# A change to a kernel

A Trainium2 kernel in Tile for eight cores. Each change is traced through the code before it is run; then its result is given, and at the end why.

## The inputs

From the reference program:

~~~python
D_MODEL = 2048
BATCH = 1
SEQ = 1024
DEPTH = 1
DEC_BATCH = 1
DEC_SEQ = 512
PAST_LEN = 128
MIX_WIDTH = D_MODEL
HEAD_DIM = 128
ATTN_WIDTH = MIX_WIDTH // 2
N_HEADS = ATTN_WIDTH // HEAD_DIM
N_KV = 2
GROUP = N_HEADS // N_KV
KV_WIDTH = N_KV * HEAD_DIM
WINDOW = 128
BLOCK = 128
ROPE_THETA = 10000.0
GMLP_WIDTH = MIX_WIDTH - ATTN_WIDTH
GMLP_HEAD_DIM = 128
N_GMLP_HEADS = GMLP_WIDTH // GMLP_HEAD_DIM
CHUNK = 128
PLE_DIM = 256
EPS = 1e-6
IN_SPLITS = (
    ATTN_WIDTH,
    ATTN_WIDTH + KV_WIDTH,
    ATTN_WIDTH + 2 * KV_WIDTH,
    2 * ATTN_WIDTH + 2 * KV_WIDTH,
    2 * ATTN_WIDTH + 2 * KV_WIDTH + GMLP_WIDTH,
    2 * ATTN_WIDTH + 2 * KV_WIDTH + 2 * GMLP_WIDTH,
)
IN_WIDTH = 2 * ATTN_WIDTH + 2 * KV_WIDTH + 3 * GMLP_WIDTH
kernel_name = "hymba_window_gqa_gmlp_sandwich_ple_encoder"
_drawn_inputs = setup_float32
def setup_float32(seed: int = 0) -> dict:
    key = jax.random.key(0)
    ks = jax.random.split(key, 16)
    f = jnp.float32
    nrm = jax.random.normal
    return {
        "x_prompt": nrm(ks[0], (BATCH, SEQ, D_MODEL), f),
        "x_sample": nrm(ks[1], (DEC_BATCH, DEC_SEQ, D_MODEL), f),
        "p_prompt": nrm(ks[2], (DEPTH, BATCH, SEQ, PLE_DIM), f),
        "p_sample": nrm(ks[3], (DEPTH, DEC_BATCH, DEC_SEQ, PLE_DIM), f),
        "pre_norm_g": 1.0 + 0.05 * nrm(ks[4], (DEPTH, D_MODEL), f),
        "w_in": nrm(ks[5], (DEPTH, D_MODEL, IN_WIDTH), f) * D_MODEL ** -0.5,
        "attn_sink": 0.5 * nrm(ks[6], (DEPTH, N_HEADS), f),
        "gmlp_ln_g": 1.0 + 0.05 * nrm(ks[7], (DEPTH, GMLP_WIDTH), f),
        "gmlp_ln_b": 0.02 * nrm(ks[8], (DEPTH, GMLP_WIDTH), f),
        "gmlp_ws": nrm(ks[9], (DEPTH, N_GMLP_HEADS, CHUNK, CHUNK), f) * CHUNK ** -0.5,
        "gmlp_bs": 1.0 + 0.05 * nrm(ks[10], (DEPTH, N_GMLP_HEADS, CHUNK), f),
        "w_out": nrm(ks[11], (DEPTH, MIX_WIDTH, D_MODEL), f) * MIX_WIDTH ** -0.5,
        "post_norm_g": 1.0 + 0.05 * nrm(ks[12], (DEPTH, D_MODEL), f),
        "w_pe": nrm(ks[13], (DEPTH, PLE_DIM, D_MODEL), f) * PLE_DIM ** -0.5,
        "w_pg": nrm(ks[14], (DEPTH, D_MODEL, D_MODEL), f) * D_MODEL ** -0.5,
    }
def setup_float32(seed=0):
    import zlib
    import numpy as np
    out = dict(_drawn_inputs(seed))
    spreads = {}
    factors = {'attn_sink': 8.0, 'gmlp_ln_b': 6.411}
    for name, (base, spread) in spreads.items():
        noise = np.random.default_rng([zlib.crc32(name.encode()), seed]).standard_normal(out[name].shape)
        drawn = base * np.exp(spread * noise) if base else spread * noise
        out[name] = __import__('jax').numpy.asarray(drawn.astype(out[name].dtype))
    for name, factor in factors.items():
        out[name] = (out[name] * factor).astype(out[name].dtype)
    return out
def setup_inputs():
    return {k: jnp.asarray(v).astype(jnp.bfloat16) for k, v in setup_float32(0).items()}
~~~

## The kernel

This version passes the check below.

~~~python
import numpy as np
import ml_dtypes
import concourse.bass as bass
from concourse import mybir
from concourse.masks import make_identity
from concourse.libnrt import ArmIdentity, get_dma_mask_from_physical
BF = mybir.dt.bfloat16
F32 = mybir.dt.float32
ACT = mybir.ActivationFunctionType
ALU = mybir.AluOpType
POOL = mybir.EngineType.Pool
SP = mybir.EngineType.SP
EPS = 1e-6
P = 128
TG = ("core_a", "core_b")
ALL = [list(range(8))]
def input_shard_spec():
    return {
        "x_prompt": (None, TG, "hbm"),
        "x_sample": (None, TG, "hbm"),
        "p_prompt": (None, None, TG, None),
        "p_sample": (None, None, TG, None),
        "pre_norm_g": (None, "hbm"),
        "attn_sink": (None, "hbm"),
        "gmlp_ln_g": (None, "hbm"),
        "gmlp_ln_b": (None, "hbm"),
        "gmlp_ws": (None, "hbm", None, None),
        "gmlp_bs": (None, "hbm", None),
        "w_out": (None, None, "hbm"),
        "post_norm_g": (None, "hbm"),
        "w_pe": (None, None, "hbm"),
        "w_pg": (None, None, "hbm"),
    }
def _rank_to_arm(arm):
    base = int(arm) - int(arm) % 8
    return {ArmIdentity(base + k, n=512).logical % 8: base + k for k in range(8)}
def _mask(src_arm, dst_arm):
    return get_dma_mask_from_physical(src_arm % 128, dst_arm % 128)
def _send(tc, cc, items_by_sem):
    for arm in tc.SwitchCoreId([POOL]):
        by_rank = _rank_to_arm(arm)
        r = arm.logical % 8
        for sem, items in items_by_sem:
            for dst, src, t in items(r):
                cc.remote_dma(
                    dst,
                    src,
                    remote_sem=sem,
                    pid=by_rank[t] % 8,
                    routing_id=arm.pa.rid,
                    dma_engine_mask=_mask(int(arm), by_rank[t]),
                )
def _exchange(tc, cc, sem, items, acquire, send=True, more=()):
    for arm in tc.SwitchCoreId([POOL]):
        by_rank = _rank_to_arm(arm)
        r = arm.logical % 8
        if send:
            for dst, src, t in items(r):
                cc.remote_dma(
                    dst,
                    src,
                    remote_sem=sem,
                    pid=by_rank[t] % 8,
                    routing_id=arm.pa.rid,
                    dma_engine_mask=_mask(int(arm), by_rank[t]),
                )
        for sem_, items_, acq in ((sem, items, acquire),) + tuple(more):
            total = sum(
                _mask(by_rank[s], int(arm)).bit_count()
                for s in range(8)
                for (_, _, t) in items_(s)
                if t == r
            )
            if total:
                cc.wait_inc(sem_, total, acquire=acq)
def _tables():
    inv = 1.0 / (10000.0 ** (np.arange(0, 128, 2, dtype=np.float32) / 128))
    rope = np.zeros((4, 128, 2, 384), np.float32)
    mask = np.zeros((4, 128, 3, 384), np.float32)
    q = np.arange(128)[:, None]
    k = np.arange(128)[None, :]
    neg = np.float32(-1e30)
    prev = np.where(k >= q, 0, neg)
    nxt = np.where(k <= q, 0, neg)
    for g in range(4):
        pos = np.concatenate([256 * g + np.arange(256), 128 * g + np.arange(128)]).astype(np.float32)
        ang = inv[:, None] * pos[None, :]
        c, s = np.cos(ang), np.sin(ang)
        rope[g, :64, 0] = c
        rope[g, 64:, 0] = c
        rope[g, :64, 1] = -s
        rope[g, 64:, 1] = s
        mask[g, :, 0, :128] = prev if g > 0 else neg
        mask[g, :, 0, 256:] = nxt
        mask[g, :, 1, :128] = prev
        mask[g, :, 1, 256:] = nxt if g < 3 else neg
        mask[g, :, 2, :128] = prev if g > 0 else neg
        mask[g, :, 2, 256:] = nxt if g < 3 else neg
    bf = ml_dtypes.bfloat16
    return rope.astype(bf), mask.astype(bf)
def kernel(tc, ins, outs):
    nc = tc.nc
    V, S, T, Y, G = nc.vector, nc.scalar, nc.tensor, nc.sync, nc.gpsimd
    R2048 = float(2048 ** 0.5)
    o = tc.keep_in_program_order
    rope_np, mask_np = _tables()
    rope_d = nc.inline_tensor(rope_np, name="rope_tab")
    mask_d = nc.inline_tensor(mask_np, name="mask_tab")
    x_rows = [ins["x_prompt"][0, 0:128], ins["x_prompt"][0, 128:256], ins["x_sample"][0]]
    p_rows = [ins["p_prompt"][0, 0, 0:128], ins["p_prompt"][0, 0, 128:256], ins["p_sample"][0, 0]]
    win_v = ins["w_in"][0]
    from contextlib import ExitStack
    with ExitStack() as es:
        sb = es.enter_context(tc.sbuf_pool(name="sb", bufs=1))
        ps = es.enter_context(tc.psum_pool(name="ps", bufs=4))
        def mm():
            return ps.tile([P, 512], F32, tag="mm", name="mm", bufs=4)
        def at(dt=F32):
            return ps.tile([P, 512 if dt == F32 else 1024], dt, tag="at", name="at", bufs=4)
        grow = sb.tile([8, P], BF, name="grow")
        pid = Y.partition_id()
        j = Y.snap(pid % 2)
        g = Y.snap(pid // 2)
        ident = sb.tile([P, P], BF, name="ident")
        make_identity(nc, ident[:])
        kvall = sb.tile([P, 7, 2, P], BF, name="kvall")
        lnst = sb.tile([P, 6], F32, name="lnst")
        lnrx = sb.tile([P, 6], F32, name="lnrx")
        mixo = sb.tile([P, 8, 384], BF, name="mixo")
        mixr = sb.tile([P, 8, 384], BF, name="mixr")
        yst = [sb.tile([P, 1], F32, name=f"yst{b}") for b in range(3)]
        yrx = [sb.tile([P, 1], F32, name=f"yrx{b}") for b in range(3)]
        x1to = sb.tile([P, 3, 8, P], BF, name="x1to")
        x1tr = sb.tile([P, 3, 8, P], BF, name="x1tr")
        xres = sb.tile([P, 3, 1024], BF, name="xres")
        ssr = sb.tile([P, 3], F32, name="ssr")
        wout = sb.tile([P, 16, 1024], BF, name="wout")
        wpga = sb.tile([P, 8, 1024], BF, name="wpga")
        wpe = sb.tile([P, 2, 1024], BF, name="wpe")
        mhalf = sb.tile([P, 3], F32, name="mhalf")
        V.memset(mhalf[:], -0.5)
        ph1 = ExitStack()
        s1 = ph1.enter_context(tc.sbuf_pool(name="s1", bufs=1))
        win = ph1.enter_context(tc.sbuf_pool(name="win", bufs=3))
        st = ExitStack()
        stp = st.enter_context(tc.sbuf_pool(name="stp", bufs=2))
        xall = stp.tile([P, 3, 1024], BF, name="xall", bufs=1)
        xT = stp.tile([P, 16, 384], BF, name="xT", bufs=1)
        warm = stp.tile([P, 512], BF, name="warm", bufs=1)
        V.memset(warm[:], 0.0)
        ones = stp.tile([P, P], BF, name="ones", bufs=1)
        V.memset(ones[:], 1.0)
        hT = s1.tile([P, 16, 384], BF, name="hT")
        gT = s1.tile([P, 8], F32, name="gT")
        rs = s1.tile([P, 3], F32, name="rs")
        xp_v = ins["x_prompt"][0].rearrange("(b p) n -> p b n", p=P)
        def load_x(lo, hi, eng):
            eng.dma_start(out=xall[:, 0:2, lo:hi], in_=xp_v[:, :, lo:hi])
            eng.dma_start(out=xall[:, 2, lo:hi], in_=x_rows[2][:, lo:hi])
        load_x(0, 256, S)
        o(S.dma_start(out=grow[:], in_=ins["pre_norm_g"][0].rearrange("(k p) -> k p", p=P)))
        def new_win():
            return win.tile([P, 16, 512], BF, name="wch", tag="wch")
        def win_rows(k, step, col, n):
            row = j * 1024 + k * P if k < 8 else (1 - j) * 1024 + (k - 8) * P
            return win_v[bass.ds(row, step * P), bass.ds(col, n)].rearrange("(k p) n -> p k n", p=P)
        def part_win(w, off, k, step):
            return o(Y.dma_start(out=w[:, k:k + step, :], in_=win_rows(k, step, j * 512 + off, 512)))
        def load_win(off, w=None, lo=0, hi=16):
            w = w or new_win()
            for k in range(lo, hi, 4):
                part_win(w, off, k, 4)
            return w
        w_vg = new_win()
        part_win(w_vg, 3584, 0, 2)
        load_x(256, 1024, Y)
        part_win(w_vg, 3584, 2, 2)
        part_win(w_vg, 3584, 4, 4)
        def after(dma, dep):
            tc.add_manual_dep(
                dma.ins, dep.ins.name,
                mybir.DependencyInfo(mybir.DependencyClass.Sync, mybir.DependencyReason.DATA),
                reason="issue order of bulk loads",
            )
        WA = 896
        cols = ((slice(0, WA), bass.ds(j * P, WA)), (slice(WA, 1024), bass.ds((1 - j) * WA, P)))
        def load_rows(dst, w, k, n, row, dep, parts=(0, 1)):
            for c in parts:
                d = Y.dma_start(
                    out=dst[:, k:k + n, cols[c][0]],
                    in_=w[bass.ds(row, n * P), cols[c][1]].rearrange("(k p) n -> p k n", p=P),
                )
                after(d, dep)
        def load_wpg(dst, half, first, last, dep):
            w = ins["w_pg"][0]
            for k, n in ((0, 2), (2, 2), (4, 3)):
                load_rows(dst, w, k, n, half * 1024 + first + k * P, dep, (0,))
            load_rows(dst, w, 0, 7, half * 1024 + first, dep, (1,))
            load_rows(dst, w, 7, 1, half * 1024 + last, dep)
        def load_late(dep):
            for q4, off in enumerate((j * 512, j * 512 + 1024, (1 - j) * 512, (1 - j) * 512 + 1024)):
                for hh in range(2):
                    load_rows(wout, ins["w_out"][0], q4 * 4 + hh * 2, 2, off + hh * 256, dep, (0,))
                load_rows(wout, ins["w_out"][0], q4 * 4, 4, off, dep, (1,))
            load_wpg(wpga, j, j * P, (1 - j) * WA, dep)
            for c in range(2):
                after(Y.dma_start(out=xres[:, 0:2, cols[c][0]], in_=xp_v[:, :, cols[c][1]]), dep)
                after(Y.dma_start(out=xres[:, 2, cols[c][0]], in_=x_rows[2][:, cols[c][1]]), dep)
        with tc.collective(
            replica_groups=ALL,
            shared_outs=[xT[:, 8:16, :], ssr[:], kvall[:], lnrx[:], mixr[:]],
            sems=8,
        ) as cc:
            sem = list(cc.sems)
            pre = s1.tile([P, 1], F32, name="pre")
            o(S.activation(pre[:], mhalf[:, 0:1], ACT.Gelu))
            wps = at()
            for _ in range(6):
                o(T.matmul(wps[:], warm[:, 0:P], warm[:], start=True, stop=True))
            pg = at(BF)
            o(T.transpose(pg[:, 0:8], grow[:], ident[0:8, 0:8]))
            o(V.tensor_scalar(gT[:], pg[:, 0:8], R2048, None, ALU.mult))
            ssq = stp.tile([P, 3], F32, name="ssq", bufs=1)
            vg = s1.tile([P, 3, 512], BF, name="vg")
            pv = [mm() for _ in range(3)]
            last_x = [None]
            def x_tiles(k0, k1):
                for k in range(k0, k1):
                    pt = at(BF)
                    for b in range(3):
                        o(T.transpose(pt[:, b * P:(b + 1) * P], xall[:, b, k * P:(k + 1) * P], ident[:]))
                    if k % 2 == 0:
                        o(V.tensor_scalar(xT[:, k, :], pt[:, 0:384], gT[:, k:k + 1], None, ALU.mult))
                    else:
                        last_x[0] = o(S.mul(xT[:, k, :], pt[:, 0:384], gT[:, k:k + 1]))
            def half_x(lo, hi):
                return lambda r: [(xT[:, 8 + lo:8 + hi, :], xT[:, lo:hi, :], r ^ 1)]
            def vg_pair(kp, blocks=(0, 1, 2)):
                for b in blocks:
                    for k in (2 * kp, 2 * kp + 1):
                        o(T.matmul(pv[b][:], xT[:, k, b * P:(b + 1) * P], w_vg[:, k, :], start=(k == 0), stop=(k == 15)))
            x_tiles(0, 2)
            vg_pair(0, (0, 1))
            x_tiles(2, 6)
            vg_pair(0, (2,))
            _send(tc, cc, [(sem[5], half_x(0, 4))])
            x_tiles(6, 8)
            vg_pair(1)
            _send(tc, cc, [(sem[6], half_x(4, 8))])
            for k in (8, 10, 12, 14):
                d = part_win(w_vg, 3584, k, 2)
                after(d, last_x[0])
            w_u = load_win(2560)
            wkv = s1.tile([P, 16, 2, P], BF, name="wkv")
            for c in range(2):
                for k in (0, 8):
                    o(Y.dma_start(out=wkv[:, k:k + 8, c, :], in_=win_rows(k, 8, j * 128 + 1024 + c * 256, 128)))
            rope = s1.tile([P, 2, 384], BF, name="rope")
            o(Y.dma_start(out=rope[:], in_=rope_d[bass.ds(g, 1)].rearrange("o p c t -> p (o c) t")))
            w_q = load_win(0)
            w_ga = load_win(1536, hi=8)
            for b in range(3):
                junk = stp.tile([P, 1024], BF, name="junk", tag=f"junk{b % 2}", bufs=1)
                if b % 2 == 0:
                    o(S.activation(junk[:], xall[:, b, :], ACT.Square, accum_out=ssq[:, b:b + 1]))
                else:
                    o(V.tensor_tensor_reduce(
                        junk[:], xall[:, b, :], xall[:, b, :], 1.0, 0.0, ALU.mult, ALU.add, ssq[:, b:b + 1],
                    ))
            _exchange(
                tc, cc, sem[7], lambda r: [(ssr[:], ssq[:], r ^ 1)], [ssr[:]],
                more=((sem[5], half_x(0, 4), [xT[:, 8:12, :]]), (sem[6], half_x(4, 8), [xT[:, 12:16, :]])),
            )
            for kp in range(2, 5):
                vg_pair(kp)
            o(V.scalar_tensor_tensor(rs[:], ssq[:], 2048 * EPS, ssr[:], ALU.add, ALU.add))
            o(G.tensor_tensor(rs[:], rs[:], mhalf[:], ALU.pow))
            vg_pair(5)
            prb = at()
            for b in range(3):
                dr = stp.tile([P, P], BF, name="dr", tag="dr", bufs=3)
                o(V.tensor_scalar(dr[:], ident[:], rs[:, b:b + 1], None, ALU.mult))
                o(T.matmul(prb[:, b * P:(b + 1) * P], ones[:], dr[:], start=True, stop=True))
            rsb = stp.tile([P, 384], BF, name="rsb", bufs=1)
            o(S.copy(rsb[:], prb[:, 0:384]))
            vg_pair(6)
            vg_pair(7)
            for q in range(4):
                o(V.tensor_tensor(
                    hT[:, 4 * q:4 * q + 4, :], xT[:, 4 * q:4 * q + 4, :],
                    rsb[:].unsqueeze(1).broadcast_to([P, 4, 384]), ALU.mult,
                ))
            st.close()
            tmp = ph1.enter_context(tc.sbuf_pool(name="tmp", bufs=2, reuse_waits="tile"))
            for b in range(3):
                S.activation(vg[:, b, :], pv[b][:], ACT.Gelu, scale=rs[:, b:b + 1])
                st6 = tmp.tile([P, 6], F32, name="st6", tag="st6")
                V.bn_stats(st6[:], vg[:, b, :])
                V.bn_aggr(lnst[:, 2 * b:2 * b + 2], st6[:])
            _exchange(tc, cc, sem[0], lambda r: [(lnrx[:], lnst[:], r ^ 1)], [lnrx[:]])
            def gemm_t(w, i):
                p = mm()
                for k in range(16):
                    T.matmul(p[:, 0:384], w[:, k, i * P:(i + 1) * P], hT[:, k, :], start=(k == 0), stop=(k == 15))
                return p
            uT = s1.tile([P, 4, 384], BF, name="uT")
            for i in range(4):
                p = gemm_t(w_u, i)
                S.activation(uT[:, i, :], p[:, 0:384], ACT.Gelu)
            last_q = [None]
            def rope_evac(p, dst3):
                sw = tmp.tile([P, 384], BF, name="sw", tag="sw")
                S.copy(sw[0:64, :], p[64:128, 0:384])
                S.copy(sw[64:128, :], p[0:64, 0:384])
                t1 = tmp.tile([P, 384], BF, name="t1", tag="t1")
                V.tensor_tensor(t1[:], p[:, 0:384], rope[:, 0, :], ALU.mult)
                t2 = tmp.tile([P, 384], BF, name="t2", tag="t2")
                V.tensor_tensor(t2[:], sw[:], rope[:, 1, :], ALU.mult)
                for o, lo, hi in dst3:
                    last_q[0] = V.tensor_tensor(o, t1[:, lo:hi], t2[:, lo:hi], ALU.add)
            pk = mm()
            for k in range(16):
                T.matmul(pk[:, 0:384], wkv[:, k, 0, :], hT[:, k, :], start=(k == 0), stop=(k == 15))
            for b, slot in ((0, 1), (1, 2), (2, 5)):
                pvv = at()
                for k in range(16):
                    T.matmul(pvv[:, 0:P], hT[:, k, b * P:(b + 1) * P], wkv[:, k, 1, :], start=(k == 0), stop=(k == 15))
                S.copy(kvall[:, slot, 1, :], pvv[:, 0:P])
            rope_evac(pk, [(kvall[:, s, 0, :], b * P, (b + 1) * P) for b, s in ((0, 1), (1, 2), (2, 5))])
            def halo(r):
                gg_, jj = r // 2, r % 2
                up = ((gg_ + 1) % 4) * 2 + jj
                dn = ((gg_ + 3) % 4) * 2 + jj
                return [
                    (kvall[:, 0], kvall[:, 2], up),
                    (kvall[:, 4], kvall[:, 5], up),
                    (kvall[:, 3], kvall[:, 1], dn),
                    (kvall[:, 6], kvall[:, 5], dn),
                ]
            _exchange(tc, cc, sem[1], halo, [kvall[:, 0], kvall[:, 3:5], kvall[:, 6]])
            after(part_win(w_ga, 1536, 8, 4), last_q[0])
            part_win(w_ga, 1536, 12, 4)
            mask = s1.tile([P, 3, 384], BF, name="mask")
            o(Y.dma_start(out=mask[:], in_=mask_d[bass.ds(g, 1)].rearrange("o p c t -> p (o c) t")))
            lng = s1.tile([P, 512], BF, name="lng")
            lnb = s1.tile([P, 512], BF, name="lnb")
            bsb = s1.tile([P, 4, P], BF, name="bsb")
            sink = s1.tile([P, 4], BF, name="sink")
            o(Y.dma_start(out=lng[:], in_=ins["gmlp_ln_g"][0:1, :].broadcast_to([P, 512])))
            o(Y.dma_start(out=lnb[:], in_=ins["gmlp_ln_b"][0:1, :].broadcast_to([P, 512])))
            o(Y.dma_start(out=bsb[:].rearrange("p h q -> p (h q)"), in_=ins["gmlp_bs"].rearrange("o h q -> o (h q)").broadcast_to([P, 512])))
            o(Y.dma_start(out=sink[:], in_=ins["attn_sink"][0:1, :].broadcast_to([P, 4])))
            wsn = s1.tile([P, 4, P], BF, name="wsn")
            ws_v = ins["gmlp_ws"][0].rearrange("h (r k) (c i) -> c k h r i", k=32, i=32)
            for c in range(4):
                for h in range(0, 4, 2):
                    o(Y.dma_start(
                        out=wsn[32 * c:32 * c + 32, h:h + 2, :].rearrange("k h (r i) -> k h r i", i=32), in_=ws_v[c][:, h:h + 2],
                    ))
            w_gg = load_win(4608)
            for c in range(2):
                o(Y.dma_start(out=wpe[:, :, cols[c][0]], in_=ins["w_pe"][0][:, cols[c][1]].rearrange("(k p) n -> p k n", p=P)))
            qT = s1.tile([P, 4, 384], BF, name="qT")
            for i in range(4):
                p = gemm_t(w_q, i)
                rope_evac(p, [(qT[:, i, :], 0, 384)])
                if i == 0:
                    load_late(last_q[0])
            wsT = s1.tile([P, 4, P], BF, name="wsT")
            V.transpose(wsT[:].rearrange("p h q -> p (h q)"), wsn[:].rearrange("p h q -> p (h q)"))
            vn = s1.tile([P, 3, 512], BF, name="vn")
            lnd = tmp.tile([P, 3], F32, name="lnd")
            lnm = tmp.tile([P, 3], F32, name="lnm")
            lnv = tmp.tile([P, 3], F32, name="lnv")
            mo = lnst[:].rearrange("p (b c) -> p c b", c=2)
            mr = lnrx[:].rearrange("p (b c) -> p c b", c=2)
            V.tensor_tensor(lnm[:], mo[:, 0, :], mr[:, 0, :], ALU.add)
            V.tensor_scalar(lnm[:], lnm[:], 0.5, None, ALU.mult)
            V.tensor_tensor(lnd[:], mo[:, 0, :], mr[:, 0, :], ALU.subtract)
            V.tensor_tensor(lnd[:], lnd[:], lnd[:], ALU.mult)
            V.tensor_tensor(lnv[:], mo[:, 1, :], mr[:, 1, :], ALU.add)
            V.scalar_tensor_tensor(lnv[:], lnd[:], 0.5, lnv[:], ALU.mult, ALU.add)
            V.tensor_scalar(lnv[:], lnv[:], 2 * EPS, None, ALU.add)
            G.tensor_tensor(lnv[:], lnv[:], mhalf[:], ALU.pow)
            for b in range(3):
                V.tensor_scalar(vn[:, b, :], vg[:, b, :], lnm[:, b:b + 1], lnv[:, b:b + 1], ALU.subtract, ALU.mult)
                V.scalar_tensor_tensor(vn[:, b, :], vn[:, b, :], float(2 ** 0.5), lng[:], ALU.mult, ALU.mult)
                V.tensor_tensor(vn[:, b, :], vn[:, b, :], lnb[:], ALU.add)
            sinkf = s1.tile([P, 4], F32, name="sinkf")
            nsink = s1.tile([P, 4], F32, name="nsink")
            V.tensor_copy(sinkf[:], sink[:])
            V.tensor_scalar(nsink[:], sink[:], -1.0, None, ALU.mult)
            scale = float(128 ** -0.5)
            gaT = s1.tile([P, 4, 384], BF, name="gaT")
            ugT = s1.tile([P, 4, 384], BF, name="ugT")
            def gate_evac(p, dst):
                th = tmp.tile([P, 384], BF, name="th", tag="th")
                S.activation(th[:], p[:, 0:384], ACT.Tanh, scale=0.5)
                V.scalar_tensor_tensor(dst, th[:], 1.0, p[:, 0:384], ALU.add, ALU.mult)
            slots = ((0, 1, 2), (1, 2, 3), (4, 5, 6))
            def attend(b):
                nm = tmp.tile([P, 4], F32, name="nm", tag="nm")
                sm_ = tmp.tile([P, 4], F32, name="sm", tag="sm")
                es_ = tmp.tile([P, 4], F32, name="es", tag="es")
                pr = tmp.tile([P, 4, 384], BF, name="pr", tag="pr")
                for h in range(4):
                    sc = at()
                    T.matmul(
                        sc[:, 0:384], qT[:, h, b * P:(b + 1) * P],
                        kvall[:, slots[b][0]:slots[b][0] + 3, 0, :], start=True, stop=True,
                    )
                    sm = tmp.tile([P, 384], F32, name="smk", tag="smk")
                    mx = tmp.tile([P, 1], F32, name="mx", tag="mx", bufs=4)
                    V.tensor_tensor_reduce(sm[:], sc[:, 0:384], mask[:, b, :], 1.0, -3.0e38, ALU.add, ALU.max, mx[:])
                    V.tensor_scalar(nm[:, h:h + 1], mx[:], -scale, nsink[:, h:h + 1], ALU.mult, ALU.min)
                    S.activation(pr[:, h, :], sm[:], ACT.Exp, bias=nm[:, h:h + 1], scale=scale, accum_out=sm_[:, h:h + 1])
                V.tensor_tensor(es_[:], nm[:], sinkf[:], ALU.add)
                S.activation(es_[:], es_[:], ACT.Exp)
                V.tensor_tensor(sm_[:], sm_[:], es_[:], ALU.add)
                V.reciprocal(sm_[:], sm_[:])
                po = at()
                for h in range(4):
                    dg = tmp.tile([P, P], BF, name="dg", tag="dg")
                    V.tensor_scalar(dg[:], ident[:], sm_[:, h:h + 1], 0.5, ALU.mult, ALU.mult)
                    pt = at()
                    for kb in range(3):
                        T.matmul(pt[:, kb * P:(kb + 1) * P], pr[:, h, kb * P:(kb + 1) * P], dg[:], start=True, stop=True)
                    pT_ = tmp.tile([P, 384], BF, name="pT_", tag="pT_")
                    S.copy(pT_[:], pt[:, 0:384])
                    for kb in range(3):
                        T.matmul(
                            po[:, h * P:(h + 1) * P], kvall[:, slots[b][kb], 1, :], pT_[:, kb * P:(kb + 1) * P],
                            start=(kb == 0), stop=(kb == 2),
                        )
                return po
            def gate_attn(b, po):
                V.tensor_tensor(
                    mixo[:, 0:4, b * P:(b + 1) * P], po[:].rearrange("p (h q) -> p h q", h=4),
                    gaT[:, :, b * P:(b + 1) * P], ALU.mult,
                )
            oTs = []
            for i in range(4):
                if i < 3:
                    po = attend(i)
                    oT = tmp.tile([P, 512], BF, name="oT", tag="oT", bufs=3)
                    V.tensor_copy(oT[:], po[:])
                    oTs.append(oT)
                gate_evac(gemm_t(w_ga, i), gaT[:, i, :])
            for b in range(3):
                gate_attn(b, oTs[b])
            _exchange(tc, cc, sem[2], lambda r: [(mixr[:, 0:4], mixo[:, 0:4], r ^ 1)], [mixr[:, 0:4]])
            for i in range(4):
                gt = tmp.tile([P, 384], BF, name="gt", tag="gt")
                gate_evac(gemm_t(w_gg, i), gt[:])
                V.scalar_tensor_tensor(ugT[:, i, :], gt[:], 0.5, uT[:, i, :], ALU.mult, ALU.mult)
                pm = at()
                for b in range(3):
                    T.matmul(pm[:, b * P:(b + 1) * P], vn[:, b, i * P:(i + 1) * P], wsT[:, i, :], start=True, stop=True)
                mx_ = tmp.tile([P, 3, P], BF, name="mixt", tag="mixt")
                V.tensor_tensor(
                    mx_[:], pm[:, 0:384].rearrange("p (b q) -> p b q", b=3),
                    bsb[:, i:i + 1, :].broadcast_to([P, 3, P]), ALU.add,
                )
                last_q[0] = V.tensor_tensor(mixo[:, 4 + i, :], mx_[:].rearrange("p b q -> p (b q)"), ugT[:, i, :], ALU.mult)
                if i % 2 == 1:
                    lo = 4 + i - 1
                    _exchange(
                        tc, cc, sem[3 + i // 2],
                        lambda r, lo=lo: [(mixr[:, lo:lo + 2], mixo[:, lo:lo + 2], r ^ 1)], [mixr[:, lo:lo + 2]],
                    )
        ph1.close()
        s2 = es.enter_context(tc.sbuf_pool(name="s2", bufs=1, reuse_waits="tile"))
        t2p = es.enter_context(tc.sbuf_pool(name="t2p", bufs=2, reuse_waits="tile"))
        wpgb = s2.tile([P, 8, 1024], BF, name="wpgb")
        gather = s2.tile([P, 8 * 3072], BF, name="gather")
        x1 = s2.tile([P, 3, 1024], BF, name="x1")
        pgbc = s2.tile([P, 1024], BF, name="pgbc")
        peh = s2.tile([P, 3, 1024], BF, name="peh")
        ptok = s2.tile([P, 2, 384], BF, name="ptok")
        pT = s2.tile([P, 2, 384], BF, name="pT")
        for c in range(4):
            for kk in range(2):
                for src, lo, hi in ((ins["p_prompt"][0, 0], 0, 256), (ins["p_sample"][0, 0], 256, 384)):
                    Y.dma_start(
                        out=ptok[32 * c:32 * c + 32, kk, lo:hi].rearrange("k (r i) -> k r i", i=32),
                        in_=src.rearrange("(r k) (a c i) -> a c k r i", k=32, c=4, i=32)[kk][c],
                    )
        for kk in range(2):
            V.transpose(pT[:, kk, :], ptok[:, kk, :])
        for c in range(2):
            Y.dma_start(out=pgbc[:, cols[c][0]], in_=ins["post_norm_g"][0:1, cols[c][1]].broadcast_to([P, WA if c == 0 else P]))
        load_wpg(wpgb, 1 - j, (1 - j) * P, j * WA, last_q[0])
        pieces = [
            (0, 0, 512), (0, 512, 384), (1, 0, 256), (2, 0, 512), (2, 512, 384),
            (1, 256, 384), (1, 640, 256), (0, WA, 128), (1, WA, 128), (2, WA, 128),
        ]
        n_p = len(pieces)
        slot = []
        off = 0
        for b, c0, w in pieces:
            slot.append([gather[:, off + r * w:off + (r + 1) * w] for r in range(8)] + [gather[:, off:off + 8 * w], gather[:, off + w:off + 8 * w]])
            off += 8 * w
        with tc.collective(
            replica_groups=ALL, shared_outs=[x1tr[:]] + [t[:] for t in yrx] + [x[9] for x in slot], sems=n_p + 7, stream="out",
        ) as c2:
            sem2 = list(c2.sems)
            def y_local(b):
                pp = [mm(), mm()]
                for c in range(2):
                    for k in range(8):
                        T.matmul(pp[c][:], mixo[:, k, b * P:(b + 1) * P], wout[:, k, c * 512:(c + 1) * 512], start=(k == 0), stop=False)
                return pp
            def y_remote(b, pp):
                for c in range(2):
                    for k in range(8):
                        T.matmul(pp[c][:], mixr[:, k, b * P:(b + 1) * P], wout[:, 8 + k, c * 512:(c + 1) * 512], start=False, stop=(k == 7))
            ygs = []
            def y_evac(b, pp):
                yg = t2p.tile([P, 1024], BF, name="yg", tag="yg", bufs=3)
                s2_ = t2p.tile([P, 2], F32, name="s2_", tag="s2_")
                jk = t2p.tile([P, 512], BF, name="jk", tag="jk")
                for c in range(2):
                    S.activation(jk[:], pp[c][:], ACT.Square, accum_out=s2_[:, c:c + 1])
                    V.scalar_tensor_tensor(yg[:, c * 512:(c + 1) * 512], pp[c][:], R2048, pgbc[:, c * 512:(c + 1) * 512], ALU.mult, ALU.mult)
                V.tensor_tensor(yst[b][:], s2_[:, 0:1], s2_[:, 1:2], ALU.add)
                _exchange(tc, c2, sem2[n_p + 1 + b], lambda r: [(yrx[b][:], yst[b][:], r ^ 1)], [yrx[b][:]])
                ygs.append(yg)
            def x1_make(b):
                yg = ygs[b]
                rs = t2p.tile([P, 1], F32, name="rs2", tag="rs2")
                V.scalar_tensor_tensor(rs[:], yst[b][:], 2048 * EPS, yrx[b][:], ALU.add, ALU.add)
                G.tensor_tensor(rs[:], rs[:], mhalf[:, 0:1], ALU.pow)
                V.scalar_tensor_tensor(x1[:, b, :], yg[:], rs[:, 0:1], xres[:, b, :], ALU.mult, ALU.add)
                pt = at(BF)
                for k in range(8):
                    T.transpose(pt[:, k * P:(k + 1) * P], x1[:, b, k * P:(k + 1) * P], ident[:])
                S.copy(x1to[:, b, 0:4].rearrange("p k q -> p (k q)"), pt[:, 0:512])
                V.tensor_copy(x1to[:, b, 4:8].rearrange("p k q -> p (k q)"), pt[:, 512:1024])
                _exchange(tc, c2, sem2[n_p + 4 + b], lambda r: [(x1tr[:, b], x1to[:, b], r ^ 1)], [x1tr[:, b]])
            pp0 = y_local(0)
            pp1 = y_local(1)
            y_remote(0, pp0)
            y_evac(0, pp0)
            pp2 = y_local(2)
            y_remote(1, pp1)
            y_evac(1, pp1)
            x1_make(0)
            y_remote(2, pp2)
            y_evac(2, pp2)
            def pe_block(b):
                for c in range(2):
                    pe = at()
                    for k in range(2):
                        T.matmul(pe[:], pT[:, k, b * P:(b + 1) * P], wpe[:, k, c * 512:(c + 1) * 512], start=(k == 0), stop=(k == 1))
                    S.mul(peh[:, b, c * 512:(c + 1) * 512], pe[:], 0.5)
            x1p = s2.tile([P, 3, 1024], BF, name="x1p")
            def pg_gemm(b, c0, w):
                pz = mm()
                for k in range(8):
                    T.matmul(pz[:, 0:w], x1to[:, b, k, :], wpga[:, k, c0:c0 + w], start=(k == 0), stop=False)
                for k in range(8):
                    T.matmul(pz[:, 0:w], x1tr[:, b, k, :], wpgb[:, k, c0:c0 + w], start=False, stop=(k == 7))
                return pz
            pe_block(0)
            V.tensor_tensor(x1p[:, 0, :], x1[:, 0, :], peh[:, 0, :], ALU.add)
            x1_make(1)
            pe_block(1)
            pe_block(2)
            v0 = outs[0][0].rearrange("(g b p) n -> b p g n", b=2, p=P)
            v1 = outs[1][0].rearrange("(g p) n -> p g n", p=P)
            out_v = [v0[0], v0[1], v1]
            def piece(i):
                b, c0, w = pieces[i]
                sl = slot[i]
                for u0 in range(0, w, P):
                    cs = slice(c0 + u0, c0 + u0 + P)
                    pz = pg_gemm(b, c0 + u0, P)
                    th = t2p.tile([P, P], BF, name="th2", tag="th2", bufs=4)
                    S.activation(th[:], pz[:, 0:P], ACT.Tanh, scale=0.5)
                    V.tensor_tensor(th[:], th[:], peh[:, b, cs], ALU.mult)
                    V.tensor_tensor(sl[0][:, u0:u0 + P], th[:], x1p[:, b, cs], ALU.add)
                for arm in tc.SwitchCoreId([POOL]):
                    by_rank = _rank_to_arm(arm)
                    r = arm.logical % 8
                    if r:
                        for u0 in range(0, w, P):
                            c2.remote_dma(
                                sl[r][:, u0:u0 + P], sl[0][:, u0:u0 + P], remote_sem=c2.sems[i],
                                pid=by_rank[0] % 8, routing_id=arm.pa.rid,
                                dma_engine_mask=_mask(int(arm), by_rank[0]), local_sem=c2.sems[n_p],
                            )
                        if i == n_p - 1:
                            c2.wait_inc(
                                c2.sems[n_p], 24 * _mask(int(arm), by_rank[0]).bit_count(),
                                acquire_for_writing=[x[0] for x in slot], block_collective=True,
                            )
                    else:
                        if i == 0:
                            c2.wait_entry_barrier(synchronizes=[x[9] for x in slot])
                        c2.wait_inc(
                            c2.sems[i], w // P * sum(_mask(by_rank[s], int(arm)).bit_count() for s in range(1, 8)),
                            acquire=[sl[9]],
                        )
                for arm in tc.SwitchCoreId([SP]):
                    if arm.logical % 8 == 0:
                        if c0 == WA:
                            Y.dma_start(out=out_v[b][:, :, WA:WA + 2 * w], in_=sl[8].rearrange("p (g n) -> p g n", g=4))
                        else:
                            for jj in range(2):
                                Y.dma_start(
                                    out=out_v[b][:, :, jj * (WA + 256) + c0:jj * (WA + 256) + c0 + w],
                                    in_=sl[8].rearrange("p (g j n) -> p j g n", g=4, j=2)[:, jj],
                                )
            piece(0)
            x1_make(2)
            for b in (1, 2):
                V.tensor_tensor(x1p[:, b, :], x1[:, b, :], peh[:, b, :], ALU.add)
            for i in range(1, n_p):
                piece(i)
~~~

## The check

Each version is built for the chip and then run in the instruction-level simulator with its race detector on. The run must end, and the outputs must be finite and agree with the reference within bounds. A version can fail by a data race, a semaphore race, a deadlock, NaN or inf, wrong values, a read of memory that it has not written, or a refusal by the build. The simulator fills memory that was never written with NaN and refuses most reads of bytes that still belong to an earlier tile. Tile gives a tile its slot at its first write; tiles of one tag take their slots in the order in which the code first writes them, while other ready work may be reordered; a deadlock over slots is found when the kernel is built.

## Change 1, to the kernel above

~~~diff
--- before.py
+++ after.py
@@ -137,6 +137,8 @@
         wout = sb.tile([P, 16, 1024], BF, name="wout")
         wpga = sb.tile([P, 8, 1024], BF, name="wpga")
         wpe = sb.tile([P, 2, 1024], BF, name="wpe")
+        ptok = sb.tile([P, 2, 384], BF, name="ptok")
+        pT = sb.tile([P, 2, 384], BF, name="pT")
         mhalf = sb.tile([P, 3], F32, name="mhalf")
         V.memset(mhalf[:], -0.5)
         ph1 = ExitStack()
@@ -206,6 +208,13 @@
             for c in range(2):
                 after(Y.dma_start(out=xres[:, 0:2, cols[c][0]], in_=xp_v[:, :, cols[c][1]]), dep)
                 after(Y.dma_start(out=xres[:, 2, cols[c][0]], in_=x_rows[2][:, cols[c][1]]), dep)
+            for c in range(4):
+                for kk in range(2):
+                    for src, lo, hi in ((ins["p_prompt"][0, 0], 0, 256), (ins["p_sample"][0, 0], 256, 384)):
+                        after(Y.dma_start(
+                            out=ptok[32 * c:32 * c + 32, kk, lo:hi].rearrange("k (r i) -> k r i", i=32),
+                            in_=src.rearrange("(r k) (a c i) -> a c k r i", k=32, c=4, i=32)[kk][c],
+                        ), dep)
         with tc.collective(
             replica_groups=ALL,
             shared_outs=[xT[:, 8:16, :], ssr[:], kvall[:], lnrx[:], mixr[:]],
@@ -476,17 +485,6 @@
         x1 = s2.tile([P, 3, 1024], BF, name="x1")
         pgbc = s2.tile([P, 1024], BF, name="pgbc")
         peh = s2.tile([P, 3, 1024], BF, name="peh")
-        ptok = s2.tile([P, 2, 384], BF, name="ptok")
-        pT = s2.tile([P, 2, 384], BF, name="pT")
-        for c in range(4):
-            for kk in range(2):
-                for src, lo, hi in ((ins["p_prompt"][0, 0], 0, 256), (ins["p_sample"][0, 0], 256, 384)):
-                    Y.dma_start(
-                        out=ptok[32 * c:32 * c + 32, kk, lo:hi].rearrange("k (r i) -> k r i", i=32),
-                        in_=src.rearrange("(r k) (a c i) -> a c k r i", k=32, c=4, i=32)[kk][c],
-                    )
-        for kk in range(2):
-            V.transpose(pT[:, kk, :], ptok[:, kk, :])
         for c in range(2):
             Y.dma_start(out=pgbc[:, cols[c][0]], in_=ins["post_norm_g"][0:1, cols[c][1]].broadcast_to([P, WA if c == 0 else P]))
         load_wpg(wpgb, 1 - j, (1 - j) * P, j * WA, last_q[0])
@@ -547,6 +545,8 @@
             x1_make(0)
             y_remote(2, pp2)
             y_evac(2, pp2)
+            for kk in range(2):
+                V.transpose(pT[:, kk, :], ptok[:, kk, :])
             def pe_block(b):
                 for c in range(2):
                     pe = at()
~~~

### Trace

1. The hunks in order.
 - Hunk 1 adds `ptok` and `pT`, each [P, 2, 384] BF, to pool `sb`, which is open for the whole kernel.
 - Hunk 2 appends sixteen `Y.dma_start` loads of `ptok` to `load_late(dep)`, each with `after(..., dep)`.
 - Hunk 3 removes the two tiles from `s2`, the sixteen loads there and the two `V.transpose` calls.
 - Hunk 4 puts the two `V.transpose(pT[:, kk, :], ptok[:, kk, :])` calls after `y_evac(2, pp2)`. No PSUM tag, semaphore list or collective output changes.

2. Names. `load_late` is called in the q loop at `i == 0`, after `ptok` is bound in `sb`, and `last_q[0]` was set by `rope_evac`. The closure `pe_block` uses the same names as before, and `load_late` adds `ptok`, which is bound by then, so the Python resolves.

3. Does the load cover all of `ptok`? For c=0, kk=0 it writes partitions 0:32, columns 0:256 from the prompt and 256:384 from the sample; c=1, kk=1 writes partitions 32:64 of the other plane; c=3, kk=1 writes 96:128. Four c by two kk by two sources are sixteen disjoint rectangles that tile [128, 2, 384]. The source view is textually the removed one: `(a c i)` with c=4, i=32 gives a=2, which kk indexes. Every byte is written before the transpose, so no read of unwritten memory arises here.

4. Does the later transpose read too early? Its input is the tile that the DMAs write, and Tile records that read-after-write and emits the wait. The extra `after` edge points from a Vector instruction that is already issued to the DMA, so it forms no cycle: the first `rope_evac` of the q loop depends on `p`, `sw`, `t1`, `t2` and `rope`, none of which comes from `ptok`. That closes both ordering and a cycle.

5. Are the transposes legal and in time? Each takes a [128, 384] bf16 SBUF operand and writes SBUF, in 32x32 blocks, 4 by 12 of them; the Trainium skill gives the Vector transpose just this block form. `pe_block(0)` follows in the code and its matmul takes `pT[:, k, 0:128]`; `pT` is written whole for kk=0 and 1 first, under the same name. Neighbours on Vector are the `y_evac(2)` multiply and add and then the `x1p` add, none of which touches `ptok` or `pT`.

6. What waits went with the removed block? The old tiles lay in `s2`, over memory released by `ph1`, so their first writes waited on that reuse. The new ones share their bytes with nothing, and no remaining instruction relied on the old waits: `pgbc`, `wpgb` and `gather` are tiles with their own release dependencies.

7. What does hunk 1 cost in space? The two tiles are 2 * 384 * 2 = 1536 B each, 3072 B together per partition, now alive in phase 1 as well. Phase 1 is the crowded phase, so it is summed with small tiles at 32 B.
 - `sb` before: `grow` 256, `ident` 256, `kvall` 3584 give 4096. `mixo`, `mixr`, `x1to`, `x1tr`, `xres` are 5 * 6144 = 30720, giving 34816. `wout` 32768, `wpga` 16384, `wpe` 4096 give 88064. Ten small tiles (`lnst`, `lnrx`, three `yst`, three `yrx`, `ssr`, `mhalf`) add 320: 88384. After the change: 91456.
 - `win`: 3 * 16 * 512 * 2 = 49152.
 - `s1`: `hT` 12288, `vg` 3072, `wkv` 8192, `rope` 1536, `uT` 3072, `mask` 2304, `lng`, `lnb`, `bsb`, `wsn` and `wsT` 5 * 1024 = 5120, `qT`, `vn`, `gaT`, `ugT` 4 * 3072 = 12288. These make 47872. Six small tiles (`gT`, `rs`, `pre`, `sink`, `sinkf`, `nsink`) add 192: 48064.

8. The pool on top of these is first `stp`, later `tmp`.
 - `stp`: `xall` 6144, `xT` 12288, `warm` 1024, `ones` 256, `ssq` 32, the two `junk` tags 4096, `dr` 768, `rsb` 768: 25376.
 - `tmp`: `st6` 64, `sw`, `t1`, `t2` 4608, the three `ln*` tiles 192, `th` 1536, `nm`, `sm`, `es` 192, `pr` 6144, `smk` 3072, `mx` 128, `dg` 512, `pT_` 1536, `oT` 3072, `gt` 1536, `mixt` 1536: 24128.
 The peak is therefore with `stp` open.

9. The total with `stp` before the change is 88384 + 48064 + 49152 + 25376 = 210976. After it, 214048. The Trainium skill's SBUF page gives 224 KiB active less 16 KiB of DMA scratch, about 208 KiB usable: 212992 B. The passing kernel has 2016 B left; the changed one is 1056 B over.

10. Could the small-tile padding or lifetimes save it? Sixteen small tiles in `sb` and `s1` plus `ssq` cost at most 544 B even if counted as zero, so the sum stays above 213500. `s1` and `win` are opened before `stp` and closed after it with `ph1`, and `s1` keeps one slot per name at `bufs=1`. An allocator that let late `s1` tiles such as `gaT` take `stp` bytes would fit, but the pools are nested and `tmp` is the one opened to take that place. With `tmp` on top the sum is 212800, which fits, so the overrun belongs to the `stp` period.

11. Phase 2 as a check: `s2` shrinks by 3072 as `sb` grows by the same, so nothing changes there: 91456 + 86016 + 9344 = 186816, far under.

12. Weighing. Data flow, ordering and operands of the moved block all close. What does not close is the phase-1 space: 214048 B against 212992 B on every schedule, met when the build places the pools. The forecast is that the build refuses the kernel for lack of SBUF space; the remaining doubt is the exact usable limit and how the pools are placed.

Verdict before the run: the build refuses it (chance of passing: 20 in 100).

### Result

The version was refused by the build.

~~~text
ValueError: Not enough space for pool "stp" with 24.78125 kb per partition, max_allocated=0 in MemoryType.SB. There was 23.59375 kb per partition left
Pool allocated at kernel.py:174
~~~

## Trying a fix

Step 9 found it: `stp` needs 24.78125 kb (25376 B), 23.59375 kb (24160 B) remain, so 1216 B are missing; hunk 1 took 3072 B. `pT` is first written in phase 2, so returning it to `s2` frees 1536 B while `ptok` still loads early.

~~~diff
--- before.py
+++ after.py
@@ -139,5 +139,4 @@
         wpe = sb.tile([P, 2, 1024], BF, name="wpe")
         ptok = sb.tile([P, 2, 384], BF, name="ptok")
-        pT = sb.tile([P, 2, 384], BF, name="pT")
         mhalf = sb.tile([P, 3], F32, name="mhalf")
         V.memset(mhalf[:], -0.5)
@@ -486,4 +485,5 @@
         pgbc = s2.tile([P, 1024], BF, name="pgbc")
         peh = s2.tile([P, 3, 1024], BF, name="peh")
+        pT = s2.tile([P, 2, 384], BF, name="pT")
         for c in range(2):
             Y.dma_start(out=pgbc[:, cols[c][0]], in_=ins["post_norm_g"][0:1, cols[c][1]].broadcast_to([P, WA if c == 0 else P]))
~~~

Freeing 1536 B leaves 25696 B for `stp`, which takes 25376 B: 320 B spare. `tmp` needs 24128 B in the same place and fits too. In phase 2, `pT` is written and read only after `ph1.close()`, with the reuse waits of `s2`. The remaining risk is a fault in the moved loads that the build refusal hid; steps 3 to 5 found none. Chance of passing: 92 in 100.

The patched version passed the check.

The run confirms that the build now places the pools and that the early loads of `ptok` and the late transposes pass; it was not run on a chip. The patch cures the fault: 25696 B is left for `stp`. It gives up only the whole-kernel life of `pT`, whose bytes in `s2` must wait for phase 1's release; the sixteen loads stay in `load_late`.

## Why change 1 failed

The rule comes from the message: a pool must fit in what the open pools leave per partition. `sb` stays open throughout, under `s1`, `win` and `stp`, so every tile in it counts in the crowded period. What protected the passing kernel was that `ptok` and `pT` lay in `s2`, opened only after `ph1.close()`; `stp` then had 1856 B to spare.

On a chip. The build refuses this version, so no program exists and nothing reaches a chip.

The trace in hindsight. Steps 7 to 10 decided it, and the message confirms step 8's sum for `stp` exactly. Step 9 is false in two numbers: "1056 B over" should be 1216 B, and "2016 B left" should be 1856 B. By its limit of 212992 B, 24320 B would remain for `stp`, 160 B more than the message leaves. The printed lines do not explain that difference. Step 12's comparison of 214048 B with 212992 B carries the same error. The refusal settles step 12's doubt about pool placement: late `s1` tiles do not borrow bytes from `stp`.

To carry over. When a change moves tiles from a late pool into one that stays open for the whole kernel, add up every period's open pools in bytes, since an earlier, tighter period may lack the room.
